# A change to a kernel

A Trainium2 kernel in raw Bass. Each change is traced through the code before it is run; then its result is given, and at the end why.

## The inputs

From the reference program:

~~~python
D_MODEL = 1024
BATCH = 1
SEQ = 512
DEPTH = 1
BLOCK = 128
EPS = 1e-6
MLA_HEADS = 8
MLA_NOPE = 64
MLA_ROPE = 32
MLA_V = 64
MLA_KV_RANK = 256
ROPE_THETA = 10000.0
DIL_PATTERNS = ((128, 1), (512, 4), (2048, 16))
N_DIL_GROUPS = 3
DIL_HEADS = 8
DIL_HEAD_DIM = 64
N_EXPERT_GROUPS = 4
EXPERTS_PER_GROUP = 8
N_EXPERTS = N_EXPERT_GROUPS * EXPERTS_PER_GROUP
TOP_K_EXPERT = 2
D_FF_EXPERT = 256
MLA_Q_COLS = MLA_HEADS * (MLA_NOPE + MLA_ROPE)
DIL_COLS = 3 * N_DIL_GROUPS * DIL_HEADS * DIL_HEAD_DIM
GATE_COLS = 2 * D_MODEL
IN_COLS = MLA_Q_COLS + MLA_KV_RANK + MLA_ROPE + DIL_COLS + GATE_COLS
DEPTH_2 = 2
HEAD_DIM = 64
MOBA_HEADS = 8
SB_HEADS = 8
MOBA_WIDTH = MOBA_HEADS * HEAD_DIM
SB_WIDTH = SB_HEADS * HEAD_DIM
ATTN_IN = 3 * (MOBA_WIDTH + SB_WIDTH)
ATTN_OUT = MOBA_WIDTH + SB_WIDTH
MOBA_BLOCK = 256
MOBA_TOPK = 3
MOBA_Q_CHUNK = 32
SB_Q_BLOCK = 128
ROPE_THETA_2 = 500000.0
ROPE_DIMS = HEAD_DIM // 4
GDN_HEADS = 8
GDN_HEAD_DIM = 128
GDN_CONV = 4
def setup_inputs(seed=0):
    out = dict(first_inputs(seed))
    for name, value in second_inputs(seed + 1).items():
        if name != "x":
            out[name + "_2"] = value
    return out
def setup_inputs(seed=0):
    import zlib
    import numpy as np
    out = dict(_drawn_inputs(seed))
    spreads = {}
    factors = {'norm_attn': 4.388,
     'b_gate': 8.0,
     'norm_ckv': 5.895,
     'q_norm_mla': 8.0,
     'k_norm_mla': 8.0,
     'q_norm_dil': 8.0,
     'k_norm_dil': 5.146,
     'b_router_group': 59.16,
     'b_router_expert': 21.522,
     'norm_mix_g_2': 3.19,
     'norm_ffn_g_2': 13.592,
     'gdn_norm_g_2': 26.694,
     'norm_ffn': 5.57}
    for name, (base, spread) in spreads.items():
        noise = np.random.default_rng([zlib.crc32(name.encode()), seed]).standard_normal(out[name].shape)
        drawn = base * np.exp(spread * noise) if base else spread * noise
        out[name] = jnp.asarray(drawn.astype(out[name].dtype))
    for name, factor in factors.items():
        out[name] = (out[name] * factor).astype(out[name].dtype)
    return out
~~~

## The kernel

This version passes the check below. Parts that the changes do not touch are left out, as marked.

~~~python
from contextlib import ExitStack
import numpy as np
import concourse.bass as bass
from concourse import mybir
F32 = mybir.dt.float32
I32 = mybir.dt.int32
U32 = mybir.dt.uint32
ALU = mybir.AluOpType
ACT = mybir.ActivationFunctionType
AX = mybir.AxisListType
P = 128
S = 512
NT = S // P
D = 1024
KD = D // P
# ... lines 16 to 19 left out
GROUPS, DIL_H, HD = 3, 8, 64
DIL = (1, 4, 16)
STRIDE = S // P
N_GRP, PER_GRP = 4, 8
NE = N_GRP * PER_GRP
FF = 256
NBLK = 2 * S // P + NE - 1
H = 8
ROPE2 = HD // 4
GD = 128
CONV = 4
CHUNK = 64
# ... lines 32 to 38 left out
def constants():
    r = np.arange(P)
    part, col = r[:, None], r[None, :]
    chunk = part // CHUNK == col // CHUNK
    strip = np.zeros((P, 31), np.float32)
# ... lines 44 to 57 left out
    parts = {
# ... lines 59 to 71 left out
        "block": np.tile(np.arange(NBLK), (P, 1)),
# ... lines 73 to 94 left out
class Queue:
    def __init__(self, engine, sem):
        self.engine, self.sem, self.count, self.waited = engine, sem, 0, {}
    def after(self, *marks):
        for sem, value in marks:
            if self.waited.get(sem.name, 0) < value:
                self.engine.wait_ge(sem, value)
                self.waited[sem.name] = value
        return self
    def run(self, instruction):
        instruction.then_inc(self.sem, 1)
        self.count += 1
        return self.sem, self.count
    def last(self):
        return (self.sem, self.count) if self.count else None
class Slot:
    def __init__(self, buf):
        self.buf, self.free = buf, []
class Ring:
    def __init__(self, bufs):
        self.slots = [Slot(b) for b in bufs]
    def take(self):
        return self.slots.pop(0)
    def give(self, slot, *marks):
        slot.free = list(marks)
        self.slots.append(slot)
class Loads:
    def __init__(self, queue, bufs, sems):
        self.queue = queue
        self.ring = Ring(bufs)
        self.sems = dict(zip([id(s) for s in self.ring.slots], sems))
        self.counts = {id(s): 0 for s in self.ring.slots}
    def load(self, view, source, *marks):
        slot = self.ring.take()
        self.queue.after(*slot.free, *marks)
        self.queue.engine.dma_start(view(slot.buf), source).then_inc(self.sems[id(slot)], 16)
        self.counts[id(slot)] += 16
        slot.ready = (self.sems[id(slot)], self.counts[id(slot)])
# ... lines 133 to 143 stand in the diff
                live.append(job)
        going = {id(j): next(j, "done") != "done" for j in reversed(live)}
        live = [j for j in live if going[id(j)]]
        if background is not None:
            background()
class Core:
    def __init__(self, nc, ctx, io, at):
        self.nc, self.ctx, self.io, self.at = nc, ctx, io, at
        self.nsem = 0
        self.PE = Queue(nc.tensor, self.sem("pe_done"))
        self.ACT = Queue(nc.scalar, self.sem("act_done"))
        self.DVE = Queue(nc.vector, self.sem("dve_done"))
        self.POOL = Queue(nc.gpsimd, self.sem("pool_done"))
        self.SP = Queue(nc.sync, self.sem("sp_done"))
        self.banks = Ring([ctx.enter_context(nc.psum_tensor(f"bank{i}", [P, 512], F32)) for i in range(8)])
        nw = 7
        self.weights = Loads(self.SP, [self.sb(f"weights{i}", [P, 2048]) for i in range(nw)],
                             [self.sem(f"weights{i}_in") for i in range(nw)])
        self.scratch = Ring([self.sb(f"scratch{i}", [P, 512]) for i in range(13)])
        self.small = Ring([self.sb(f"small{i}", [P, 32]) for i in range(12)])
        self.xT = self.sb("xT", [P, KD, S])
        self.hT = self.sb("hT", [P, KD, S])
        self.arena = self.sb("arena", [P, 24 * S])
        self.mixed = self.sb("mixed", [P, KD, S])
# ... lines 168 to 170 left out
        self.h_ready = []
        self.h_free = []
        self.later = []
        self.padded = Ring([self.sb(f"padded_q{i}", [P, H, P]) for i in range(2)])
# ... lines 175 to 177 left out
        return self.ctx.enter_context(self.nc.sbuf_tensor("sb_" + name, shape, dt))
    def const(self, name, rows=P):
        a, n = self.at[name]
        if a >= self.at["dist0"][0]:
            a -= self.at["dist0"][0]
            return self.mixed[:, 0:3, :].rearrange("p a t -> p (a t)")[0:rows, a:a + n]
        return self.consts[0:rows, a:a + n]
    def barrier(self):
        marks = [q.last() for q in (self.PE, self.ACT, self.DVE, self.POOL) if q.last()]
        for q in (self.PE, self.ACT, self.DVE, self.POOL):
            q.after(*marks)
    def load_once(self, queue, dst, src, name):
        sem = self.sem(name)
        queue.engine.dma_start(dst, src).then_inc(sem, 16)
        return sem, 16
    def weight_chunk(self, w, c0, n, kt=KD, k0=0):
        src = w[k0 * P:(k0 + kt) * P, c0:c0 + n].rearrange("(k p) n -> p k n", p=P)
        slot = self.weights.load(lambda b: b[:, 0:kt * n].rearrange("p (k n) -> p k n", k=kt), src)
        slot.w = slot.buf[:, 0:kt * n].rearrange("p (k n) -> p k n", k=kt)
        return slot
    def feature_product(self, slot, m, actT, kt, marks, bank=None, first=True, last=True):
        nc, PE = self.nc, self.PE
        if bank is None:
            bank = self.banks.take()
            PE.after(*bank.free)
        PE.after(slot.ready, *marks)
        for k in range(kt):
            mm = nc.tensor.matmul(bank.buf[:], slot.w[:, k, m * P:(m + 1) * P], actT[:, k, :],
                                  start=first and k == 0, stop=last and k == kt - 1)
        return bank, PE.run(mm)
    def token_product(self, slot, n, toks, kt, marks, c0=0, bank=None, at=0):
        nc, PE = self.nc, self.PE
# ... lines 210 to 213 left out
        for k in range(kt):
            mm = nc.tensor.matmul(bank.buf[:, at:at + n], toks(k), slot.w[:, k, c0:c0 + n],
                                  start=k == 0, stop=k == kt - 1)
        return bank, PE.run(mm)
    def inv_rms_rows(self, squares, n, width):
        nc, PE, A, V = self.nc, self.PE, self.ACT, self.DVE
        bank = self.banks.take()
        PE.after(*bank.free)
        for k in range(n):
            sq, mark = squares(k)
            PE.after(mark)
            mm = PE.run(nc.tensor.matmul(bank.buf[:], self.const("ones"), sq.buf[:],
# ... lines 226 to 238 left out
        nc, V, A = self.nc, self.DVE, self.ACT
        out = self.hT if out is None else out
        inv, ready = self.inv_rms_rows(lambda k: self.square_tile(self.xT[:, k, :], self.x_ready[k]), KD, D)
        V.after(ready, *self.h_free)
        self.h_ready = []
# ... lines 244 to 251 left out
    def inv_rms_small(self, sums, width, mark, eps=True):
        nc, A, V = self.nc, self.ACT, self.DVE
# ... lines 254 to 258 left out
        nc, A, V = self.nc, self.ACT, self.DVE
# ... lines 260 to 273 left out
        nc, G = self.nc, self.POOL
# ... lines 275 to 287 left out
    def transpose_blocks(self, blocks, rows, marks):
        nc, PE = self.nc, self.PE
        bank = self.banks.take()
        PE.after(*bank.free, *marks)
        for i, b in enumerate(blocks):
            mm = nc.tensor.transpose(bank.buf[0:rows, i * P:(i + 1) * P], b, self.const("ident"))
        return bank, PE.run(mm)
    def copy(self, out, src, marks, on=None):
        self.turn = not self.turn
        if on == "act" or (on is None and self.turn):
            self.ACT.after(*marks)
            return self.ACT.run(self.nc.scalar.copy(out, src))
        self.DVE.after(*marks)
        return self.DVE.run(self.nc.vector.tensor_copy(out, src))
    turn = False
    def add_residual(self, bank, m, j, gate=None):
        nc, V = self.nc, self.DVE
# ... lines 305 to 320 left out
        nc, PE, A, V = self.nc, self.PE, self.ACT, self.DVE
        n = blocks * P
        bank = self.banks.take()
# ... lines 324 to 357 left out
        slot = self.padded.take()
# ... lines 359 to 372 left out
        nc, V, A = self.nc, self.DVE, self.ACT
# ... lines 374 to 381 left out
        for out, turn, add in ((sin, 0.0, 0.0), (cos, 0.25, TWO_PI / 4)):
# ... lines 383 to 404 left out
        nc, PE, V = self.nc, self.PE, self.DVE
# ... lines 406 to 441 left out
def setup(c):
# ... lines 443 to 450 left out
    c.col = {name: c.cols[:, i:i + n] for name, (i, n) in COLS.items()}
    c.ada_b = c.col["ada_b"].rearrange("p (l j) -> p l j", l=2)
    c.conv_w = c.col["conv"].rearrange("p (t j) -> p t j", t=CONV)
    nrow = sum(n for _, n in ROWS.values())
    c.rows = c.sb("rows", [P, nrow])
    c.row = {name: c.rows[:, i:i + n] for name, (i, n) in ROWS.items()}
    c.pos = c.sb("pos", [P, 2 * NT], I32)
    sem = c.sem("parameters_in")
    for dst, src in ((c.cols[:], io["cols"]), (c.rows[:], io["rows"].partition_broadcast(P)), (c.pos[:], io["positions"])):
        nc.gpsimd.dma_start(dst, src).then_inc(sem, 16)
# ... lines 461 to 468 left out
    for slot in c.padded.slots:
        slot.free = [c.POOL.run(nc.gpsimd.memset(slot.buf[:], 0.0))]
# ... lines 471 to 490 left out
    nc, PE, A, V, G = c.nc, c.PE, c.ACT, c.DVE, c.POOL
    w_in = c.io["w_in"]
# ... lines 493 to 497 left out
    free = []
    for g in range(GROUPS):
        ready = []
# ... lines 501 to 506 left out
        def tile(i, slot, half, dst, part, g, ready, free):
            heads = DIL_H // 2
            bank, m = c.token_product(slot, 256, fold(c, g, i), KD, c.h_ready)
            if i == NT - 1:
                c.weights.give(slot, m)
            yield
            if part == 2:
                m = c.copy(v[:, i, half * 256:(half + 1) * 256], bank.buf[:, 0:256], [m, *free])
                c.banks.give(bank, m)
                ready.append(m)
                return
            n = c.scratch.take()
            V.after(*n.free)
            src = bank.buf[:, 0:256].rearrange("p (h d) -> p h d", h=heads)
            m = c.head_norm(src, heads, HD, n.buf[:, 0:256].rearrange("p (h d) -> p h d", h=heads), [m])
            c.banks.give(bank, m)
            yield
            yield
            tb, m = c.transpose_blocks([n.buf[:, j * P:(j + 1) * P] for j in range(2)], P, [m])
            c.scratch.give(n, m)
            gain = columns(c.col["qdil" if part == 0 else "kdil"], g)
            A.after(m, *free)
            m = A.run(nc.scalar.activation(dst[:, 2 * half:2 * half + 2, i * P:(i + 1) * P],
                                           tb.buf[:, 0:256].rearrange("p (a t) -> p a t", a=2),
                                           ACT.Identity, scale=gain))
            c.banks.give(tb, m)
            ready.append(m)
        pipelined(projections(), 4, c.idle)
        last = []
# ... lines 536 to 541 left out
        def head(g, i, lo, h, t, ready, last):
            blocks = i - lo + 1
            dist = c.const(f"dist{g}")
            bias = [(c.const("slope")[:, h * P:(h + 1) * P], dist[:, (2 - blocks) * P:] if g == 0 else dist, 0)]
            def query():
                if h == 0:
                    t["q"], t["q_in"] = c.pad_queries(q, slice(i * P, (i + 1) * P), ready)
                return t["q"].buf[:, h, :], t["q_in"]
            def out():
                if h == 0:
                    t["out"] = c.head_pair_banks()
                if h == DIL_H - 1:
                    c.padded.give(t["q"], c.PE.last())
                return c.pair_columns(t["out"], h)
            def done(m):
                if h < DIL_H - 1:
                    return
                for r in range(2):
                    mc = c.copy(c.kept(outs[g][:, i, :], r), c.kept(t["out"][r].buf[:], r), [m])
                    c.banks.give(t["out"][r], mc)
                    last.append(mc)
                last.append(m)
                yield
            return c.softmax_job(query, k[:, h // 2, lo * P:(i + 1) * P], blocks, bias, 1.0,
                                 lambda b: v[:, lo + b, (h // 2) * P:(h // 2 + 1) * P], out,
                                 negmax[:, g, i, h:h + 1], den[:, g, i, h:h + 1], ready, done)
        pipelined(heads_of(), 6, c.idle)
        free = last
# ... lines 570 to 576 left out
                mm = nc.tensor.transpose(bank.buf[0:DIL_H, i * P:(i + 1) * P], src[:, g, i, :], c.const("ident"))
# ... lines 578 to 604 left out
    bank = c.banks.take()
# ... lines 606 to 609 left out
            mm = nc.tensor.matmul(bank.buf[:, at:at + DIL_H], t8[:, g, folded(g, i)], c.const("ident", DIL_H)[:, 0:DIL_H],
                                  start=True, stop=True)
# ... lines 612 to 614 left out
    ready = c.copy(coef.buf[:, 0:ncf], bank.buf[:, 0:ncf], [m, *coef.free], "dve")
# ... lines 616 to 624 left out
        tb, m = c.transpose_blocks([outs[g][:, i, j * P:(j + 1) * P] for j in range(4)], P, [m])
# ... lines 626 to 635 left out
    pipelined((spread(g, i) for g in range(GROUPS) for i in range(NT)), 3)
# ... lines 637 to 639 left out
    nc, PE, A, V, G = c.nc, c.PE, c.ACT, c.DVE, c.POOL
    w_in, w_ukv = c.io["w_in"], c.io["w_ukv"]
# ... lines 642 to 645 left out
    ready = []
# ... lines 647 to 655 left out
        tb, m = c.transpose_blocks([n.buf[:, j * MLA_D:(j + 1) * MLA_D] for j in range(heads)], MLA_D, [m])
# ... lines 657 to 664 left out
        bank, m = c.token_product(slot, wq, fold(c, 0, i), KD, c.h_ready)
# ... lines 666 to 675 left out
        for part in range(MLA_H // heads_q):
# ... lines 677 to 680 left out
    slot = c.weight_chunk(w_in, C_CKV, KV_RANK)
    slot2 = c.weight_chunk(w_in, C_CKV + KV_RANK, ROPE)
    def ckv(i):
        bank, m = c.token_product(slot, KV_RANK, fold(c, 0, i), KD, c.h_ready)
        bank, m = c.token_product(slot2, ROPE, fold(c, 0, i), KD, c.h_ready, bank=bank, at=KV_RANK)
        slot.used = m
# ... lines 687 to 693 left out
        tb, m = c.transpose_blocks([n.buf[:, j * P:(j + 1) * P] for j in range(2)], P, [m])
# ... lines 695 to 702 left out
    pipelined((ckv(i) for i in range(NT)), 3, c.idle)
    c.weights.give(slot, slot.used)
    c.weights.give(slot2, slot.used)
    slot = c.weight_chunk(w_ukv, 0, MLA_H * (NOPE + MLA_V), kt=KV_RANK // P)
    def kvtile(i, half):
        heads = 4
        bank, m = c.token_product(slot, 512, lambda kk: ckvT[:, kk, i * P:(i + 1) * P], 2, ckv_ready, c0=512 * half)
        slot.used = m
# ... lines 711 to 723 left out
    pipelined((kvtile(i, half) for half in range(2) for i in range(NT)), 5, c.idle)
# ... lines 725 to 727 left out
    nc, PE, V = c.nc, c.PE, c.DVE
    def head(i, h, t):
        def query():
            if not pairs:
                return q[0:MLA_D, h, i * P:(i + 1) * P], []
            if h == 0:
                t["q"], t["q_in"] = c.pad_queries(q, slice(i * P, (i + 1) * P), ready)
            return t["q"].buf[:, h, :], t["q_in"]
        def out():
            if h == 0:
                t["out"] = c.head_pair_banks()
            if pairs and h == H - 1:
                c.padded.give(t["q"], c.PE.last())
            return c.pair_columns(t["out"], h)
        def done(m):
            if h < H - 1:
                return
            sums, o = t["sums"], c.scratch.take()
            V.after(m, *o.free)
            mr = V.run(nc.vector.reciprocal(sums.buf[:, 0:H], sums.buf[:, 0:H]))
            V.after(mr)
            for r in range(2):
                mo = V.run(nc.vector.tensor_tensor(
                    c.kept(o.buf[:], r), c.kept(t["out"][r].buf[:], r),
                    sums.buf[:, r:H:2].unsqueeze(2).to_broadcast([P, H // 2, HD]), ALU.mult))
                c.banks.give(t["out"][r], mo)
            c.small.give(sums, mo)
            c.small.give(t["negmax"], mo)
            yield
            tb, mt = c.transpose_blocks([o.buf[:, j * P:(j + 1) * P] for j in range(4)], P, [mo])
            c.scratch.give(o, mt)
            mt = c.copy(c.mixed[:, out0:out0 + 4, i * P:(i + 1) * P],
                        tb.buf[:].rearrange("p (a t) -> p a t", a=4), [mt])
            c.banks.give(tb, mt)
            c.mixed_ready.append(mt)
        if h == 0:
            t["sums"], t["negmax"] = c.small.take(), c.small.take()
            V.after(*t["negmax"].free)
            c.ACT.after(*t["sums"].free)
        return (yield from c.softmax_job(
            query, keys(h)[:, 0:(i + 1) * P], i + 1, [(c.const("ident"), c.const("causal"), i * P)], scale,
            lambda b: v[:, b, (h // 2) * P:(h // 2 + 1) * P], out,
            t["negmax"].buf[:, h:h + 1], t["sums"].buf[:, h:h + 1], ready, done))
# ... lines 771 to 777 left out
    nc, PE, A, V = c.nc, c.PE, c.ACT, c.DVE
    merged = c.arena[:, 0:KD * S].rearrange("p (a t) -> p a t", a=KD)
    c.barrier()
    ready = []
# ... lines 782 to 784 left out
        def column(m_, jj=jj, gates=gates, projs=projs):
# ... lines 786 to 808 left out
        pipelined((column(m_) for m_ in range(2)), 2, c.idle)
# ... lines 810 to 813 left out
def project_out(c, w, actT, kt, ready, gate=None):
    per = 16 // 2
    for jj in range(KD // 2):
        banks = [None, None]
# ... lines 818 to 824 left out
        for m_ in range(2):
            j = 2 * jj + m_
            c.add_residual(banks[m_], m, j, None if gate is None else gate(j))
def moe(c):
    nc, io, PE, A, V, G = c.nc, c.io, c.PE, c.ACT, c.DVE, c.POOL
# ... lines 830 to 832 left out
    def take(n, dt=None):
        a = L[:, at[0]:at[0] + n]
        at[0] += n
        return a if dt is None else a.bitcast(dt)
    NL = N_GRP + NE
# ... lines 838 to 872 left out
    bank = c.banks.take()
    PE.after(*bank.free)
    for i in range(NT):
        c.token_product(wg, N_GRP, fold(c, 0, i), KD, c.h_ready, bank=bank, at=i * NL)
        _, m = c.token_product(we, NE, fold(c, 0, i), KD, c.h_ready, bank=bank, at=i * NL + N_GRP)
# ... lines 878 to 944 left out
            mm = nc.tensor.matmul(rank.buf[:, i * NE:(i + 1) * NE], c.const("before" if j == i else "ones"),
                                  both[:, j, :], start=j == 0, stop=j == i)
# ... lines 947 to 988 left out
    G.after((tsem, 16), slots_ready)
    for n in range(2):
        for i in range(NT):
            nc.gpsimd.indirect_dma_start(
                out=c.table_dram, out_offset=bass.IndirectOffsetOnAxis(ap=sloti[:, n * NT + i:n * NT + i + 1], axis=0),
                in_=c.const("token")[:, i:i + 1], in_offset=None).then_inc(tsem, 16)
    G.after((tsem, 16 * (1 + 2 * NT)))
# ... lines 996 to 1073 left out
    tail = [c.sem(f"combine{i}") for i in range(NT)]
    both_y = xb + yb
    tail_free = [[] for _ in range(3)]
    for i in range(NT):
        pair = (both_y[2 * (i % 3)], both_y[2 * (i % 3) + 1])
        G.after(*tail_free[i % 3])
        for n in range(2):
            nc.gpsimd.indirect_dma_start(out=pair[n], out_offset=None, in_=c.y_dram,
                                         in_offset=bass.IndirectOffsetOnAxis(ap=sloti[:, n * NT + i:n * NT + i + 1], axis=0)
                                         ).then_inc(tail[i], 16)
# ... lines 1084 to 1097 left out
def head_groups(c):
    nc, PE, A, V, G = c.nc, c.PE, c.ACT, c.DVE, c.POOL
    w_in = c.io["attn_w_in_2"]
    qa, ka, va, qb, kb, vb = (c.arena[:, j * 4 * S:(j + 1) * 4 * S].rearrange("p (a t) -> p a t", a=4)
# ... lines 1102 to 1106 left out
    def tile(i, slot, part, dst, hf):
        bank, m = c.token_product(slot, 256, fold(c, 0, i), KD, c.h_ready)
        if i == NT - 1:
            c.weights.give(slot, m)
        yield
        if part in (2, 5):
            m = c.copy(dst[:, i, hf * 256:(hf + 1) * 256], bank.buf[:, 0:256], [m])
            c.banks.give(bank, m)
            ready.append(m)
            return
        n = c.scratch.take()
        m = c.copy(n.buf[:, 0:256], bank.buf[:, 0:256], [m, *n.free])
        c.banks.give(bank, m)
        n3 = n.buf[:, 0:256].rearrange("p (h d) -> p h d", h=heads)
        m = c.rope(n3[:, :, 0:half], n3[:, :, half:2 * half], c.cos2[:, i, :], c.sin2[:, i, :], heads, half,
                   [m, c.rope_ready])
        yield
        yield
        tb, m = c.transpose_blocks([n.buf[:, j * P:(j + 1) * P] for j in range(2)], P, [m])
        c.scratch.give(n, m)
        m = c.copy(dst[:, 2 * hf:2 * hf + 2, i * P:(i + 1) * P],
                   tb.buf[:, 0:256].rearrange("p (a t) -> p a t", a=2), [m])
        c.banks.give(tb, m)
        ready.append(m)
# ... lines 1131 to 1152 left out
    padded = c.arena[:, 4 * S:12 * S].rearrange("p (h t) -> p h t", h=H)
# ... lines 1154 to 1156 left out
    def head(h):
        t = h // 2
        sp = []
        for j in range(NT):
# ... lines 1161 to 1169 left out
            m = A.run(nc.scalar.activation(s.buf[:, 0:n], s.buf[:, 0:n], ACT.Exp, scale=-1.0))
            A.after(m)
            m = A.run(nc.scalar.activation(s.buf[:, 0:n], s.buf[:, 0:n], ACT.Ln, bias=1.0))
            V.after(m)
            m = V.run(nc.vector.scalar_tensor_tensor(out=s.buf[:, 0:n], in0=zb.buf[:, 0:n], scalar=0.0,
                                                     in1=s.buf[:, 0:n], op0=ALU.max, op1=ALU.add))
            c.banks.give(zb, m)
# ... lines 1177 to 1183 stand in the diff
            cb = c.banks.take()
            PE.after(*cb.free)
            nc.tensor.matmul(cb.buf[:, 0:n], kb[:, t, i * P:(i + 1) * P], padded[:, h, i * P:S], start=True, stop=False)
            nc.tensor.matmul(cb.buf[:, 0:P], c.const("ident"), c.const("sb_mask"), start=False, stop=False)
            for j in range(i, NT):
                PE.after(sp[j][1])
                mm = nc.tensor.matmul(cb.buf[:, (j - i) * P:n], c.const("neg_from" if j == i else "neg_ones"),
                                      sp[j][0].buf[:, 0:S - j * P], start=False, stop=j == NT - 1)
            m = PE.run(mm)
# ... lines 1193 to 1198 left out
        ob = c.banks.take()
        PE.after(*ob.free, *[m for _, m in ws])
        for q in range(NT):
            for i in range(q + 1):
                mm = nc.tensor.matmul(ob.buf[:, q * P:(q + 1) * P], ws[i][0].buf[:, (q - i) * P:(q - i + 1) * P],
                                      vb[:, i, t * P:(t + 1) * P], start=i == 0, stop=i == q)
        m = PE.run(mm)
        for w, _ in ws:
            c.scratch.give(w, m)
        m = c.copy(o[:, :, h * HD:(h + 1) * HD], c.kept(ob.buf[:], h % 2), [m])
# ... lines 1209 to 1215 stand in the diff
        c.banks.give(tb, m)
        c.mixed_ready.append(m)
def swiglu(c, layer):
    nc, A, V = c.nc, c.ACT, c.DVE
    w_in, w_out = c.io["ffn_w_in_2"][layer], c.io["ffn_w_out_2"][layer]
    hid = c.arena[:, 0:KH * S].rearrange("p (a t) -> p a t", a=KH)
    c.barrier()
    ready = []
    for jj in range(KH // 2):
        gs, us = c.weight_chunk(w_in, jj * 256, 256), c.weight_chunk(w_in, HID + jj * 256, 256)
        for m_ in range(2):
            gb, m1 = c.feature_product(gs, m_, c.hT, KD, c.h_ready)
            ub, m2 = c.feature_product(us, m_, c.hT, KD, c.h_ready)
            dst = hid[:, 2 * jj + m_, :]
# ... lines 1230 to 1237 left out
        c.weights.give(us, m2)
        c.idle()
    c.h_free = [c.PE.last()]
    project_out(c, w_out, hid, KH, ready[-1:], gate=lambda j: c.mod[:, layer, 5, j:j + 1])
def delta_net(c):
    nc, PE, A, V, G = c.nc, c.PE, c.ACT, c.DVE, c.POOL
    w_in = c.io["gdn_w_in_2"]
    HG = 4
    c.barrier()
    qT, kT, ktok, vtok = (c.arena[:, j * HG * S:(j + 1) * HG * S].rearrange("p (a t) -> p a t", a=HG)
# ... lines 1248 to 1253 stand in the diff
    PE.after(*bank.free)
    for i in range(NT):
# ... lines 1256 to 1262 stand in the diff
    m = V.run(nc.vector.tensor_tensor(x, b3[:, :, 0:H], over(c.row["dt_bias"]), ALU.add))
    A.after(m)
    m1 = A.run(nc.scalar.activation(beta, b3[:, :, H:], ACT.Sigmoid))
    c.banks.give(bank, m1)
    m = A.run(nc.scalar.activation(t, x, ACT.Abs))
    A.after(m)
    m = A.run(nc.scalar.activation(t, t, ACT.Exp, scale=-1.0))
    A.after(m)
    m = A.run(nc.scalar.activation(t, t, ACT.Ln, bias=1.0))
    m = A.run(nc.scalar.activation(c.row["a_log"], c.row["a_log"], ACT.Exp))
# ... lines 1273 to 1279 left out
    flat = lambda a: a.rearrange("p t h -> p (t h)")
    nc.tensor.matmul(bank.buf[:, 0:NT * H], c.const("chunk_upto"), flat(g), start=True, stop=True)
    m = PE.run(nc.tensor.matmul(bank.buf[:, NT * H:2 * NT * H], c.const("chunk_all"), flat(g), start=True, stop=True))
    V.after(m)
    m = V.run(nc.vector.tensor_copy(flat(gcum), bank.buf[:, 0:NT * H]))
    V.after(m)
# ... lines 1286 to 1293 stand in the diff
    c.mixed_ready = []
# ... lines 1295 to 1366 stand in the diff
        def product(left, right, width=P, marks=()):
            bank = c.banks.take()
            PE.after(*bank.free, *marks)
            for hh in range(HG):
                mm = nc.tensor.matmul(bank.buf[:, hh * width:(hh + 1) * width], left(hh), right(hh),
                                      start=True, stop=True)
            return bank, PE.run(mm)
        def block(s, hh):
            return s.buf[:, hh * P:(hh + 1) * P]
        def tile(i, hg=hg, tail=tail, st=st):
            tok = slice(i * P, (i + 1) * P)
            hs = slice(hg * HG, (hg + 1) * HG)
            per_head = lambda a: a[:, i, hs].unsqueeze(2).to_broadcast([P, HG, P])
# ... lines 1380 to 1382 left out
            dec, erow = c.scratch.take(), c.scratch.take()
# ... lines 1384 to 1389 left out
            m_e = A.run(nc.scalar.activation(erow.buf[:], rb.buf[:], ACT.Exp))
# ... lines 1391 to 1395 left out
            gb, m1 = product(lambda hh: kT[:, hh, tok], lambda hh: kT[:, hh, tok], marks=tail)
# ... lines 1397 to 1399 left out
            V.after(m1, m_dec, *at_.free)
            m = V.run(nc.vector.tensor_tensor(at_.buf[:], gb.buf[:], dec.buf[:], ALU.mult))
            c.banks.give(gb, m)
            V.after(m, m2)
            m_at = V.run(nc.vector.tensor_tensor(at_.buf[:], at_.buf[:], bb.buf[:], ALU.mult))
            c.banks.give(bb, m_at)
            qb, m3 = product(lambda hh: kT[:, hh, tok], lambda hh: qT[:, hh, tok])
            V.after(m3)
# ... lines 1408 to 1420 stand in the diff
            V.after(m_at, *xt.free, *xn.free, *am.free)
            m = V.run(nc.vector.tensor_tensor(g4(am.buf[:]), g4(at_.buf[:]), level(0), ALU.mult))
            V.after(m)
            m = V.run(nc.vector.tensor_tensor(g4(xt.buf[:]), over_heads(c.const("ident")), g4(am.buf[:]), ALU.subtract))
            tb, mt = c.transpose_blocks([block(xt, hh) for hh in range(HG)], P, [m])
            m_x = c.copy(xn.buf[:], tb.buf[:], [mt], "act")
            c.banks.give(tb, m_x)
            m_xt, m_b = m, m
            yield
            for l in range(1, LEVELS):
# ... lines 1431 to 1436 left out
                if l < LEVELS - 1:
                    b1, ma = product(lambda hh: block(xt, hh), lambda hh: block(am, hh), marks=[m, m_xt])
                b2, mb = product(lambda hh: block(am, hh), lambda hh: block(xt, hh), marks=[m, m_xt])
                m_b = mb
                if l < LEVELS - 1:
                    V.after(ma)
                    m_x = V.run(nc.vector.tensor_tensor(xn.buf[:], xn.buf[:], b1.buf[:], ALU.subtract))
                    c.banks.give(b1, m_x)
                V.after(mb)
# ... lines 1446 to 1452 stand in the diff
            m_w = c.copy(w.buf[:], wb.buf[:], [m2, m_b], "act")
            c.banks.give(ub, m_u)
            c.banks.give(wb, m_w)
            c.scratch.give(xt, m2)
# ... lines 1457 to 1466 stand in the diff
                                          state[:, hh, :], start=True, stop=True)
                m = PE.run(mm)
# ... lines 1469 to 1508 stand in the diff
        sq, m = c.square_tile(c.mixed[:, h, :], c.mixed_ready)
        PE.after(m, *sums.free)
        m = PE.run(nc.tensor.matmul(sums.buf[0:8, :], c.const("strip")[:, 15 - h:23 - h], sq.buf[:],
# ... lines 1512 to 1518 stand in the diff
    mr = V.run(nc.vector.reciprocal(rows.buf[0:8, :], rows.buf[0:8, :]))
    done = []
    for hf in range(H // 2):
        slot = c.weight_chunk(w_in, 3 * H * GD + hf * 256, 256)
        for m_ in range(2):
            h = 2 * hf + m_
            zb, m = c.feature_product(slot, m_, c.hT, KD, c.h_ready)
            z = c.scratch.take()
            A.after(m, *z.free)
            m = A.run(nc.scalar.activation(z.buf[:], zb.buf[:], ACT.Silu))
# ... lines 1529 to 1536 stand in the diff
                                                      op0=ALU.mult, op1=ALU.mult))
            c.banks.give(bank, m1)
            V.after(m, m1)
            m = V.run(nc.vector.tensor_tensor(c.mixed[:, h, :], c.mixed[:, h, :], z.buf[:], ALU.mult))
            c.scratch.give(z, m)
            done.append(m)
        c.weights.give(slot, PE.last())
    c.scratch.give(rows, PE.last())
    c.h_free = [PE.last()]
# ... lines 1546 to 1548 left out
def build(nc, io, at, out):
    with ExitStack() as ctx:
# ... lines 1551 to 1584 left out
        for k in range(KD):
            c.SP.after(c.h_ready[k])
            nc.sync.dma_start(out[k * P:(k + 1) * P, :], c.hT[:, k, :]).then_inc(sem, 16)
        nc.sync.wait_ge(sem, 16 * KD)
def kernel(**inputs):
# ... lines 1590 to 1602 left out
    row = {"qmla": a["q_norm_mla"][0], "kmla": a["k_norm_mla"][0], "b_rg": a["b_router_group"][0],
# ... lines 1604 to 1618 left out
    io = {n: nc.dram_tensor(n, v.shape, mybir.dt.from_np(v.dtype), kind="ExternalInput").ap()
# ... lines 1620 to 1624 left out
~~~

## The check

Each version is built for the chip and then run in the instruction-level simulator with its race detector on. The run must end, and the outputs must be finite and agree with the reference within bounds. A version can fail by a data race, a semaphore race, a deadlock, NaN or inf, wrong values, a read of memory that it has not written, or a refusal by the build. The simulator fills memory that was never written with NaN and refuses most reads of bytes that still belong to an earlier tile.

## Change 1, to the kernel above

~~~diff
--- before.py
+++ after.py
@@ -133,11 +133,12 @@
         return slot
     def give(self, slot, *marks):
         self.ring.give(slot, *marks)
-def pipelined(jobs, depth, background=None):
+def pipelined(jobs, depth, background=None, every=1):
     jobs, live = iter(jobs), []
-    more = True
+    more, rounds = True, 0
     while more or live:
-        if more and len(live) < depth:
+        rounds += 1
+        if more and len(live) < depth and (rounds % every == 0 or not live):
             job = next(jobs, None)
             more = job is not None
             if more:
@@ -1177,7 +1178,7 @@
             V.after(m)
             m = V.run(nc.vector.tensor_tensor(s.buf[:, 0:P], s.buf[:, 0:P], c.const("sb_keep"), ALU.mult))
             sp.append((s, m))
-            yield
+        yield
         ws = []
         for i in range(NT):
             n = S - i * P
@@ -1209,7 +1210,7 @@
         c.banks.give(ob, m)
         done.append(m)
     done = []
-    pipelined((head(h) for h in range(H)), 2, c.idle)
+    pipelined((head(h) for h in range(H)), 3, c.idle)
     for i in range(NT):
         tb, m = c.transpose_blocks([o[:, i, j * P:(j + 1) * P] for j in range(4)], P, done)
         m = c.copy(c.mixed[:, 4:8, i * P:(i + 1) * P], tb.buf[:].rearrange("p (a t) -> p a t", a=4), [m])
@@ -1248,6 +1249,10 @@
                           for j in range(4))
     for j in range(8):
         c.scratch.give(Slot(c.arena[:, (16 + j) * S:(17 + j) * S]))
+    for t in c.padded.slots:
+        for j in range(2):
+            slot = Slot(t.buf[:, 4 * j:4 * j + 4, :].rearrange("p h t -> p (h t)"))
+            c.scratch.give(slot, *t.free)
     g4 = lambda a: a.rearrange("p (h t) -> p h t", h=HG)
     slot = c.weight_chunk(w_in, 4 * H * GD, 2 * H)
     bank = c.banks.take()
@@ -1256,7 +1261,8 @@
         _, m = c.token_product(slot, 2 * H, fold(c, 0, i), KD, c.h_ready, bank=bank, at=i * 2 * H)
     c.weights.give(slot, m)
     col = c.gate_cols
-    x, t, g, beta, gcum, gtot, bexp, kdec = (col[:, j, :, :] for j in range(8))
+    x, t, g, beta, gcum, kdec1, bexp, kdec0 = (col[:, j, :, :] for j in range(8))
+    kdec = kdec0
     b3 = bank.buf[:, 0:NT * 2 * H].rearrange("p (t n) -> p t n", t=NT)
     over = lambda r: r.unsqueeze(1).to_broadcast([P, NT, H])
     V.after(m)
@@ -1286,8 +1292,14 @@
     m = V.run(nc.vector.tensor_tensor(flat(kdec), bank.buf[:, NT * H:2 * NT * H], flat(gcum), ALU.subtract))
     c.banks.give(bank, m)
     A.after(m)
-    A.run(nc.scalar.activation(kdec, kdec, ACT.Exp))
+    mk = A.run(nc.scalar.activation(kdec, kdec, ACT.Exp))
     m = A.run(nc.scalar.activation(bexp, gcum, ACT.Exp))
+    V.after(mk)
+    in_second = c.const("chunk_all")[:, P - 1:P]
+    mk = V.run(nc.vector.tensor_scalar(flat(kdec1), flat(kdec), in_second, None, ALU.mult))
+    V.after(mk)
+    mk = V.run(nc.vector.tensor_tensor(flat(kdec0), flat(kdec0), flat(kdec1), ALU.subtract))
+    V.after(mk)
     V.after(m, m1)
     cols_ready = V.run(nc.vector.tensor_tensor(bexp, bexp, beta, ALU.mult))
     state = c.state
@@ -1295,72 +1307,79 @@
     for hg in range(H // HG):
         sums = c.banks.take()
         PE.after(*sums.free)
-        vfree, staged, tail = [], [], []
-        for part, dst in ((0, qT), (1, kT), (2, None)):
-            for hf in range(2):
-                slot = c.weight_chunk(w_in, part * H * GD + hg * HG * GD + hf * 256, 256)
-                def tile(m_, slot=slot, part=part, dst=dst, hf=hf):
-                    hh = 2 * hf + m_
-                    ct = part * H + hg * HG + hh
-                    bank, m = c.feature_product(slot, m_, c.hT, KD, c.h_ready)
-                    slot.used = m
-                    yield
-                    acc = c.scratch.take()
-                    V.after(m, *acc.free)
-                    tap = lambda d: c.conv_w[:, CONV - 1 - d, ct:ct + 1]
-                    m = V.run(nc.vector.tensor_scalar(acc.buf[:], bank.buf[:], tap(0), None, ALU.mult))
-                    for d in range(1, CONV):
-                        V.after(m)
-                        m = V.run(nc.vector.scalar_tensor_tensor(
-                            out=acc.buf[:, d:S], in0=bank.buf[:, 0:S - d], scalar=tap(d), in1=acc.buf[:, d:S],
-                            op0=ALU.mult, op1=ALU.add))
-                    c.banks.give(bank, m)
-                    yield
-                    if part < 2:
-                        A.after(m)
-                        m = A.run(nc.scalar.activation(dst[:, hh, :], acc.buf[:], ACT.Silu))
-                        A.after(m)
-                        m = A.run(nc.scalar.activation(acc.buf[:], dst[:, hh, :], ACT.Square))
-                        row = part * HG + hh
-                        PE.after(m)
-                        m = PE.run(nc.tensor.matmul(sums.buf[0:8, :], c.const("strip")[:, 15 - row:23 - row],
-                                                    acc.buf[:], start=row == 0, stop=row == 7))
-                        c.scratch.give(acc, m)
-                        staged.append(m)
-                    else:
-                        A.after(m)
-                        m = A.run(nc.scalar.activation(acc.buf[:], acc.buf[:], ACT.Silu))
-                        yield
-                        tb, m = c.transpose_blocks([acc.buf[:, i * P:(i + 1) * P] for i in range(NT)], P, [m])
-                        c.scratch.give(acc, m)
-                        m = c.copy(vtok[:, :, hh * P:(hh + 1) * P], tb.buf[:].rearrange("p (i d) -> p i d", i=NT), [m])
-                        c.banks.give(tb, m)
-                        tail.append(m)
-                pipelined((tile(m_) for m_ in range(2)), 2)
-                c.weights.give(slot, slot.used)
+        staged, tail = [], []
+        def channel(slot, m_, part, hh, sums=sums, staged=staged, tail=tail, hg=hg):
+            ct = part * H + hg * HG + hh
+            bank, m = c.feature_product(slot, m_, c.hT, KD, c.h_ready)
+            if m_ == 1:
+                c.weights.give(slot, m)
+            yield
+            acc = c.scratch.take()
+            V.after(m, *acc.free)
+            tap = lambda d: c.conv_w[:, CONV - 1 - d, ct:ct + 1]
+            m = V.run(nc.vector.tensor_scalar(acc.buf[:], bank.buf[:], tap(0), None, ALU.mult))
+            for d in range(1, CONV):
+                V.after(m)
+                m = V.run(nc.vector.scalar_tensor_tensor(
+                    out=acc.buf[:, d:S], in0=bank.buf[:, 0:S - d], scalar=tap(d), in1=acc.buf[:, d:S],
+                    op0=ALU.mult, op1=ALU.add))
+            c.banks.give(bank, m)
+            dst = acc.buf[:] if part == 2 else (qT, kT)[part][:, hh, :]
+            A.after(m)
+            m = A.run(nc.scalar.activation(dst, acc.buf[:], ACT.Silu))
+            if part < 2:
+                A.after(m)
+                m = A.run(nc.scalar.activation(acc.buf[:], dst, ACT.Square))
+            yield
+            yield
+            if part < 2:
+                row = part * HG + hh
+                PE.after(m)
+                m = PE.run(nc.tensor.matmul(sums.buf[0:8, :], c.const("strip")[:, 15 - row:23 - row],
+                                            acc.buf[:], start=row == 0, stop=row == 7))
+                c.scratch.give(acc, m)
+                staged.append(m)
+            else:
+                tb, m = c.transpose_blocks([acc.buf[:, i * P:(i + 1) * P] for i in range(NT)], P, [m])
+                c.scratch.give(acc, m)
+                m = c.copy(vtok[:, :, hh * P:(hh + 1) * P], tb.buf[:].rearrange("p (i d) -> p i d", i=NT), [m])
+                c.banks.give(tb, m)
+                tail.append(m)
+        def channels(hg=hg, channel=channel):
+            for part in range(3):
+                for hf in range(2):
+                    slot = c.weight_chunk(w_in, part * H * GD + hg * HG * GD + hf * 256, 256)
+                    for m_ in range(2):
+                        yield channel(slot, m_, part, 2 * hf + m_)
+        pipelined(channels(), 4)
         rows = c.scratch.take()
-        A.after(*staged, *rows.free)
+        V.after(*rows.free)
+        A.after(*staged, V.run(nc.vector.memset(rows.buf[:], 0.0)))
         m = A.run(nc.scalar.activation(rows.buf[0:8, :], sums.buf[0:8, :], ACT.Sqrt, bias=c.eps[0:8, 0:1]))
         c.banks.give(sums, m)
         V.after(m)
         mr = V.run(nc.vector.reciprocal(rows.buf[0:8, :], rows.buf[0:8, :]))
-        for row in range(8):
+        def normalise(row, mr=mr, rows=rows, tail=tail):
             dst = (qT if row < HG else kT)[:, row % HG, :]
             bank = c.banks.take()
             PE.after(mr, *bank.free)
-            m = PE.run(nc.tensor.matmul(bank.buf[:], c.const("ident", 8)[:, row:row + 1].to_broadcast([8, P]),
-                                        rows.buf[0:8, :], start=True, stop=True))
+            m = PE.run(nc.tensor.matmul(bank.buf[:], c.const("ident")[:, row:row + 1].to_broadcast([P, P]),
+                                        rows.buf[:], start=True, stop=True))
             V.after(m)
             m = V.run(nc.vector.scalar_tensor_tensor(out=dst, in0=dst, scalar=GD ** -0.5 if row < HG else 1.0,
                                                      in1=bank.buf[:], op0=ALU.mult, op1=ALU.mult))
             c.banks.give(bank, m)
             tail.append(m)
-        c.scratch.give(rows, PE.last())
-        for hh in range(HG):
-            tb, m = c.transpose_blocks([kT[:, hh, i * P:(i + 1) * P] for i in range(NT)], P, tail)
+            if row < HG:
+                return
+            hh = row - HG
+            yield
+            tb, m = c.transpose_blocks([kT[:, hh, i * P:(i + 1) * P] for i in range(NT)], P, [m])
             m = c.copy(ktok[:, :, hh * P:(hh + 1) * P], tb.buf[:].rearrange("p (i d) -> p i d", i=NT), [m])
             c.banks.give(tb, m)
             tail.append(m)
+        pipelined((normalise(row) for row in range(8)), 3)
+        c.scratch.give(rows, PE.last())
         V.after(*tail)
         state_ready = [V.run(nc.vector.memset(state[:], 0.0))]
         st = {"ready": state_ready}
@@ -1408,13 +1427,24 @@
             m_attn = V.run(nc.vector.tensor_tensor(dec.buf[:], qb.buf[:], dec.buf[:], ALU.mult))
             attn = dec
             c.banks.give(qb, m_attn)
-            G.after(m_e, *tail)
-            qe, kb, vb, kd = (c.scratch.take() for _ in range(4))
-            G.after(*qe.free, *kb.free, *vb.free, *kd.free, cols_ready)
-            m_qe = G.run(nc.gpsimd.tensor_tensor(g4(qe.buf[:]), qT[:, :, tok], g4(erow.buf[:]), ALU.mult))
+            kb, vb, q0, q1, kd = (c.scratch.take() for _ in range(5))
+            G.after(m_e, cols_ready, *tail, *kb.free, *vb.free, *q0.free, *q1.free, *kd.free)
+            for n, s in enumerate((q0, q1)):
+                mine, other = (slice(n * CHUNK, (n + 1) * CHUNK), slice((1 - n) * CHUNK, (2 - n) * CHUNK))
+                t0 = i * P + n * CHUNK
+                G.run(nc.gpsimd.tensor_tensor(g4(s.buf[:])[:, :, mine], qT[:, :, t0:t0 + CHUNK],
+                                              g4(erow.buf[:])[:, :, mine], ALU.mult))
+                m_q = G.run(nc.gpsimd.memset(g4(s.buf[:])[:, :, other], 0.0))
             G.run(nc.gpsimd.tensor_tensor(g4(kb.buf[:]), g4(ktok[:, i, :]), per_head(bexp), ALU.mult))
-            G.run(nc.gpsimd.tensor_tensor(g4(vb.buf[:]), g4(vtok[:, i, :]), per_head(beta), ALU.mult))
-            m_kd = G.run(nc.gpsimd.tensor_tensor(g4(kd.buf[:]), g4(ktok[:, i, :]), per_head(kdec), ALU.mult))
+            m_kb = G.run(nc.gpsimd.tensor_tensor(g4(vb.buf[:]), g4(vtok[:, i, :]), per_head(beta), ALU.mult))
+            ends = c.small.take()
+            A.after(*ends.free)
+            m_ends = A.run(nc.scalar.copy(ends.buf[:, 0:2 * HG].rearrange("p (h n) -> p h n", n=2),
+                                          g4(erow.buf[:])[:, :, CHUNK - 1:P:CHUNK]))
+            m_kd = G.run(nc.gpsimd.tensor_tensor(g4(kd.buf[:]), g4(ktok[:, i, :]), per_head(kdec1), ALU.mult))
+            G.after(m_kd)
+            m_k0 = G.run(nc.gpsimd.tensor_tensor(g4(ktok[:, i, :]), g4(ktok[:, i, :]), per_head(kdec0), ALU.mult))
+            c.scratch.give(erow, m_ends, m_q)
             yield
             level = lambda l: over_heads(c.const("levels")[:, l * P:(l + 1) * P])
             xt, xn, am = c.scratch.take(), c.scratch.take(), c.scratch.take()
@@ -1446,7 +1476,7 @@
                 m_xt = V.run(nc.vector.tensor_tensor(xt.buf[:], xt.buf[:], b2.buf[:], ALU.subtract))
                 c.banks.give(b2, m_xt)
                 yield
-            ub, m1 = product(lambda hh: block(xt, hh), lambda hh: block(vb, hh), marks=[m_xt, m_kd])
+            ub, m1 = product(lambda hh: block(xt, hh), lambda hh: block(vb, hh), marks=[m_xt, m_kb])
             wb, m2 = product(lambda hh: block(kb, hh), lambda hh: block(xt, hh))
             u, w = xn, am
             m_u = c.copy(u.buf[:], ub.buf[:], [m1, m_b], "act")
@@ -1457,10 +1487,11 @@
             c.scratch.give(kb, m2)
             c.scratch.give(at_, m_xt)
             yield
-            for cc in range(P // CHUNK):
+            ob = c.banks.take()
+            for cc, q_ in enumerate((q0, q1)):
                 rows_ = slice(cc * CHUNK, (cc + 1) * CHUNK)
                 nb = c.banks.take()
-                PE.after(*nb.free, m_w, m_qe, *st["ready"])
+                PE.after(*nb.free, m_w, m_q, *st["ready"])
                 for hh in range(HG):
                     mm = nc.tensor.matmul(nb.buf[rows_, hh * P:(hh + 1) * P],
                                           w.buf[:, hh * P + cc * CHUNK:hh * P + (cc + 1) * CHUNK],
@@ -1469,40 +1500,38 @@
                 V.after(m, m_u)
                 m_v = V.run(nc.vector.tensor_tensor(u.buf[rows_, :], u.buf[rows_, :], nb.buf[rows_, :], ALU.subtract))
                 c.banks.give(nb, m_v)
-                ob = c.banks.take()
-                PE.after(*ob.free, m_attn)
-                PE.after(m_v)
+                if cc == 0:
+                    PE.after(*ob.free)
                 for hh in range(HG):
-                    cs = slice(hh * P + cc * CHUNK, hh * P + (cc + 1) * CHUNK)
-                    o_ = ob.buf[:, hh * CHUNK:(hh + 1) * CHUNK]
-                    nc.tensor.matmul(o_, state[:, hh, :], qe.buf[:, cs], start=True, stop=False)
-                    mm = nc.tensor.matmul(o_, u.buf[rows_, hh * P:(hh + 1) * P], attn.buf[rows_, cs],
-                                          start=False, stop=True)
+                    mm = nc.tensor.matmul(ob.buf[:, hh * P:(hh + 1) * P], state[:, hh, :], block(q_, hh),
+                                          start=cc == 0 and hh == 0, stop=False, skip_group_check=True)
                 m_o = PE.run(mm)
                 sb_ = c.banks.take()
-                PE.after(*sb_.free)
+                PE.after(*sb_.free, m_v, m_k0)
                 for hh in range(HG):
-                    mm = nc.tensor.matmul(sb_.buf[:, hh * P:(hh + 1) * P], kd.buf[rows_, hh * P:(hh + 1) * P],
-                                          u.buf[rows_, hh * P:(hh + 1) * P], start=True, stop=True)
+                    keys = ktok[:, i, hh * P:(hh + 1) * P] if cc == 0 else block(kd, hh)
+                    mm = nc.tensor.matmul(sb_.buf[:, hh * P:(hh + 1) * P], keys, block(u, hh), start=True, stop=True)
                 m_s = PE.run(mm)
-                V.after(m_s, m_o)
+                V.after(m_s, m_o, m_ends)
                 for hh in range(HG):
-                    end = hh * P + (cc + 1) * CHUNK - 1
                     m = V.run(nc.vector.scalar_tensor_tensor(
-                        out=state[:, hh, :], in0=state[:, hh, :], scalar=erow.buf[:, end:end + 1],
+                        out=state[:, hh, :], in0=state[:, hh, :], scalar=ends.buf[:, 2 * hh + cc:2 * hh + cc + 1],
                         in1=sb_.buf[:, hh * P:(hh + 1) * P], op0=ALU.mult, op1=ALU.add))
                 c.banks.give(sb_, m)
                 st["ready"] = [m]
-                t0 = i * P + cc * CHUNK
-                m = c.copy(c.mixed[:, hg * HG:(hg + 1) * HG, t0:t0 + CHUNK],
-                           ob.buf[:, 0:HG * CHUNK].rearrange("p (h t) -> p h t", h=HG), [m_o], "act")
-                c.banks.give(ob, m)
-                c.mixed_ready.append(m)
                 yield
-            last = [PE.last(), V.last(), m_qe]
-            for s in (dec, erow, qe, vb, kd, xn, am):
-                c.scratch.give(s, *last)
-        pipelined((tile(i) for i in range(NT)), 1)
+            PE.after(m_v, m_attn)
+            for hh in range(HG):
+                mm = nc.tensor.matmul(ob.buf[:, hh * P:(hh + 1) * P], block(u, hh), block(attn, hh),
+                                      start=False, stop=True, skip_group_check=True)
+            m_o = PE.run(mm)
+            m = c.copy(c.mixed[:, hg * HG:(hg + 1) * HG, tok], g4(ob.buf[:]), [m_o], "act")
+            c.banks.give(ob, m)
+            c.mixed_ready.append(m)
+            c.small.give(ends, V.last())
+            for s in (dec, q0, q1, vb, kd, xn, am):
+                c.scratch.give(s, m_o, m_k0)
+        pipelined((tile(i) for i in range(NT)), 2, every=3)
         c.barrier()
     sums = c.banks.take()
     for h in range(H):
@@ -1512,7 +1541,8 @@
                                     start=h == 0, stop=h == H - 1))
         c.scratch.give(sq, m)
     rows = c.scratch.take()
-    A.after(m, *rows.free)
+    V.after(*rows.free)
+    A.after(m, V.run(nc.vector.memset(rows.buf[:], 0.0)))
     m = A.run(nc.scalar.activation(rows.buf[0:8, :], sums.buf[0:8, :], ACT.Sqrt, bias=c.eps[0:8, 0:1], scale=1.0 / GD))
     c.banks.give(sums, m)
     V.after(m)
@@ -1529,8 +1559,8 @@
             c.banks.give(zb, m)
             bank = c.banks.take()
             PE.after(mr, *bank.free)
-            m1 = PE.run(nc.tensor.matmul(bank.buf[:], c.const("ident", 8)[:, h:h + 1].to_broadcast([8, P]),
-                                         rows.buf[0:8, :], start=True, stop=True))
+            m1 = PE.run(nc.tensor.matmul(bank.buf[:], c.const("ident")[:, h:h + 1].to_broadcast([P, P]),
+                                         rows.buf[:], start=True, stop=True))
             V.after(m1)
             m1 = V.run(nc.vector.scalar_tensor_tensor(out=c.mixed[:, h, :], in0=c.mixed[:, h, :],
                                                       scalar=c.col["gdn_norm"], in1=bank.buf[:],
~~~

### Trace

1. The hunks, in order.
 - `pipelined` gains `every` and a `rounds` counter.
 - `head` in stick-breaking: the `yield` moves out of the `j` loop, and depth goes 2 to 3 (scratch ring, banks).
 - Two padded buffers, in halves, join the scratch ring.
 - `gtot` becomes `kdec1`; `kdec` is split into `kdec0` and `kdec1`.
 - The channel stage becomes one depth-4 pipeline; `rows` is zeroed and contracted over 128 rows; `normalise` is pipelined.
 - Tile preparation: `q0`, `q1` replace `qe`; a new small slot `ends`; `ktok` is scaled in place; `erow` is released early.
 - Tile recurrence: full 128-row products, one `ob` bank per tile, depth 2 with `every=3`.
 - The final `rows` gets the same zeroing.

2. `pipelined` at `every=1`: `rounds % 1 == 0` always holds, so other callers are unchanged. Advancement is newest first (`reversed(live)`). Every wait names a mark already issued, so each wait looks back in program order and no cycle can form.

3. Stick-breaking at depth 3: can 13 scratch slots run out? Round 1 takes 4 for head 0. Round 2 takes 4 for head 1, then head 0 enters the `ws` loop. If that loop frees `sp[i]` per turn and yields afterwards, round 3 holds 4 (`ws` of head 0), 4 (`sp` of head 1), 4 (head 2) and one more `w`: 13, exactly the ring. With no yield there, a head lives two rounds and depth 3 is never reached. Turn `i` reads only `sp[j]` with `j >= i`, so freeing per turn is legal. The lines that set `w` are left out. The printed lines give no overrun, but this stays open.

4. Padded halves: `t.buf[:, 4 * j:4 * j + 4, :]` is 4 × 128 = 512 contiguous floats, a scratch shape. `*t.free` is carried along, and `c.barrier()` above puts the compute engines behind earlier users. Scratch becomes 13 + 8 + 4 = 25. The zeros in the padded queries are lost, which matters only if `pad_queries` runs later; the printed code after this point in the function makes no such call.

5. `kdec`: `chunk_all` column 127 should be 1 for partitions 64 to 127, by its name and the printed `chunk` mask. `V.after(mk)` precedes the multiply, and another precedes the subtraction. `kdec0` becomes exactly zero in the second half and `kdec1` zero in the first. `cols_ready` comes later on the same queue after `V.after(mk)`, so the GPSIMD wait on it covers both. No printed use of `gtot` remains.

6. Channels: job r issues its product in round r+1 and its strip matmul three rounds later. Job 0 ends in round 4 and job 4 starts in round 5, so rows 0 to 7 reach `sums` in order and `start=row == 0` is first. The weight slot is given at `m_ == 1`, whose product follows that of `m_ == 0`. For a key, `Silu`, `A.after(m)`, `Square`, then `PE.after(m)` is complete. For values, the in-place `Silu` mark survives two yields to `transpose_blocks`. Banks: `sums`, two products and one transpose at most.

7. `rows`: could rows 8 to 127 feed NaN into the product? `nc.vector.memset(rows.buf[:], 0.0)` writes all 128 first, and ACT waits for it before `Sqrt`. `reciprocal` touches only 0:8, so no infinity arises. The identity column then selects one row. `normalise` waits on `mr`, and its key transposes wait on their own scaling mark. Closed, here and in the final copy.

8. GPSIMD preparation: the wait line covers all five frees, `m_e`, `cols_ready` and `tail`. For n=0, columns 0:64 of each head get `qT * erow` and 64:128 get zero; n=1 mirrors it. Together every byte of `q0` and `q1` is written. `m_kb` follows both `kb` and `vb`, so the weakened mark on `ub` is enough. `ktok` is overwritten after `G.after(m_kd)`, behind the earlier reads by `kb` and `kd`.

9. `ends`: does the ACT copy of `erow` wait for the ACT `Exp` that wrote it? Only `A.after(*ends.free)` is printed. The Trainium skill's VectorE page says back-to-back instructions on one engine do not make a read after write safe, and the kernel elsewhere puts `A.after(m)` in such places. Between `m_e` and the copy, `dec` is finished in left-out lines. VectorE and ACT may not read one PSUM bank together, so if VectorE subtracts out of `rb` after `m_e` and ACT then exponentiates `dec`, the ACT wait covers `m_e`. Those lines are not shown, so a hole is possible but not established. The select `CHUNK - 1:P:CHUNK` gives columns 63 and 127 and fills indices `2 * hh + cc`. VectorE waits on `m_ends`.

10. Early release of `erow` with `m_ends, m_q`: its printed readers are the ACT copy and the two GPSIMD products, both before those marks. The state update now reads `ends`. Closed.

11. Tile schedule: the printed yields give 11 steps if `LEVELS` is 6 and each level yields once. On that count tile 0 runs rounds 1 to 11, with chunks in 9 and 10. Tile 1 starts in round 3, on that count with chunks in 11 and 12. On that count, in round 11 tile 1 goes first, but tile 0 set `st["ready"]` in round 10. On that count tile 2 starts in round 12 (chunks 20, 21), tile 3 in round 15 (23, 24). State order holds. Two tiles need about 11 slots each, 22 of 25. Across yields only `ob` holds a bank.

12. `ob`: the `start=True` matmul at cc=0, hh=0 clears the whole bank's bits on all quadrants, per the Trainium skill's PSUM page. Heads 1 to 3 then find clear bits and overwrite; cc=1 and the attention product accumulate. No second start hits this bank before `give`. Zeroed query halves add zero.

13. State update at cc=0 contracts all of `u`, whose second half is uncorrected but finite and written (`m_u`, through `m_v`). `kdec0` is zero there. At cc=1 `kd` is zero in the first half. VectorE rewrites the second half of `u` only after waiting on `m_s`. `V.after(m_s, m_o, m_ends)` keeps the state write behind its readers.

14. The attention product now uses the full 128 × 128 `attn`, where separate 64 × 64 blocks were used before. Are the off-diagonal blocks zero? `dec` needs a mask that is causal inside each chunk, and a chunk-limited mask, `chunk_upto`, exists among the constants. The masking lines are left out. A mask that was only causal would give wrong values.

15. Releases: `m_o` follows every PE read of `dec`, `q0`, `q1`, `vb`, `kd`, `u` and `w`; `ends` goes with `V.last()`, after the last scalar read. Closed.

16. Weighing: no printed line establishes a fault. Three points depend on left-out lines: the ACT read of `erow` (a race), the chunk mask on `dec` (wrong values), and the stick-breaking scratch count (a build stop). The riskiest new access is the in-place `ktok` scaling feeding full-height state products, closed by `G.after(m_kd)` and `PE.after(*sb_.free, m_v, m_k0)`. The forecast is a pass, with the `erow` race the leading alternative.

Verdict before the run: it passes the check (chance of passing: 70 in 100).

### Result

The version failed with a data race.

~~~text
RaceCondition: Single-core race (core 0)
READ(sb_arena) without proper synchronization with prior op WRITE(sb_arena) which is Activation instruction #979, but this READ is only synchronized with Activation instructions through #978.
Prior Instruction I-13912 : ACT Activation wait:S[dve_done]>=1682 out=[dt.float32@sb_arena_set+8704:[[12288, 128], [1, 512]]] in=[dt.float32@bank3_set:[[512, 128], [1, 512]], 0, 1, 0] func=ActivationFunctionType.Exp  update:S[act_done]++1
Current Instruction I-13955 : ACT TensorCopy out=[dt.float32@sb_small8_set:[[32, 128], [1, 8]]] in=[dt.float32@sb_arena_set+8767:[[12288, 128], [64, 8]]]  update:S[act_done]++1
~~~

## Trying a fix

Step 9 found this. The prior write, ACT #979 (I-13912), is the `Exp` from bank3 into `erow`, an arena slot at 8704; I-13955 is the `ends` copy into sb_small8, synchronized only through #978. `A.after(*ends.free)` lacks `m_e`, which the repair must supply.

~~~diff
--- before.py
+++ after.py
@@ -1439,5 +1439,5 @@
             m_kb = G.run(nc.gpsimd.tensor_tensor(g4(vb.buf[:]), g4(vtok[:, i, :]), per_head(beta), ALU.mult))
             ends = c.small.take()
-            A.after(*ends.free)
+            A.after(m_e, *ends.free)
             m_ends = A.run(nc.scalar.copy(ends.buf[:, 0:2 * HG].rearrange("p (h n) -> p h n", n=2),
                                           g4(erow.buf[:])[:, :, CHUNK - 1:P:CHUNK]))
~~~

The mark `m_e` belongs to the `Exp` that writes `erow`, so the copy now reads it after that write completes. The mark is already issued, so no cycle and no extra slot arises. The other new reads after writes on one engine carry waits. What remains is a fault hidden behind this race: the off-diagonal blocks of `attn` rest on left-out mask lines, and a later race in the recurrence is possible. A pass is likely. Chance of passing: 85 in 100.

The patched version passed the check.

The run confirms that the copy into `ends` lacked a wait on `m_e`; the patched version was not run on a chip. The patch cures the fault with one wait on the mark of the instruction that wrote `erow`. It takes back no part of the change. The printed lines show no other place to mend.

## Why change 1 failed

The deciding rule comes from the message: issue order on ACT is not completion. Before the change, VectorE read `erow` after `V.after(m_s, m_o)`, and PE had waited for `m_qe`, which GPSIMD ran after `m_e`. Moving the read onto ACT left that chain.

On a chip the harm is unclear (not run). The VectorE page measured stale same-engine reads, including a ScalarE accumulator output used as the next `scale`, but an intervening DVE op removed the VectorE case, and whether another ACT instruction intervenes here is not printed.

The trace in hindsight. Step 9 asked the right question and quoted the only printed wait. It then supposed a chain through `dec` by which "the ACT wait covers `m_e`". No printed line contains such a wait, and the message shows that none covered the read. Step 16 weighed the hole as one of three open points under "no printed line establishes a fault" and forecast a pass.

The printed code gave a strong sign, although lines between `m_e` and the copy are left out: `m_e` is a named mark, the printed lines hand it to `G.after(m_e, cols_ready, ...)` alone, and the same file writes `A.after(m)` between dependent ACT instructions, as in the Silu and Square pair of `channel`.

Steps 3 and 14 left the scratch count and the chunk mask open. The patched version keeps those lines and passes, so neither stops the check. For 11 steps a tile, the round counts of step 11 (9, 10; 11, 12; 20, 21; 23, 24) recount correctly. Step 10 is right about the release of `erow` only.

To carry over. When a change moves a read to the engine that produced the data, look in that engine's queue for a wait on the producer's own mark, or on a mark known to come after the producer's completion. A wait that only another engine makes, or a chain that is supposed and not read in the code, does not close it.
